# A change to a kernel

A Trainium2 kernel in raw Bass for eight cores. Each change is traced through the code before it is run; then its result is given, and at the end why.

## The inputs

From the reference program:

~~~python
D_MODEL = 2048
BATCH = 16
SEQ = 2048
DEPTH = 2
WIDTH_POOL = D_MODEL // 4
WIDTH_CONV = (3 * D_MODEL) // 8
WIDTH_SGU = D_MODEL - WIDTH_POOL - WIDTH_CONV
POOL_WINDOWS = (2, 4, 8, 16)
N_POOL_GROUPS = len(POOL_WINDOWS)
POOL_GROUP_DIM = WIDTH_POOL // N_POOL_GROUPS
CONV_WIDTH = 31
N_SGU_HEADS = 6
SGU_HEAD_DIM = WIDTH_SGU // N_SGU_HEADS
CHUNK = 128
D_FF = 4 * D_MODEL
IN_WIDTH = WIDTH_POOL + 2 * WIDTH_CONV + 2 * WIDTH_SGU
N_MOD = 6
LN_EPS = 1e-5
ALPHA = (2.0 * DEPTH) ** 0.25
BETA = (8.0 * DEPTH) ** -0.25
MOD_INIT = 0.5
kernel_name = 'hybrid_pool_conv_sgu_deepnorm_block'
def setup_inputs(seed: int = 0) -> dict:
    key = jax.random.key(seed)
    ks = jax.random.split(key, 24)
    f32 = jnp.float32
    nrm = lambda k, shape, s: jax.random.normal(k, shape, f32) * s
    L, D = DEPTH, D_MODEL
    return {
        'x': nrm(ks[0], (BATCH, SEQ, D), 1.0),
        'c': nrm(ks[1], (BATCH, D), 1.0),
        'w_mod': nrm(ks[2], (L, D, N_MOD * D), MOD_INIT * D ** -0.5),
        'b_mod': nrm(ks[3], (L, N_MOD * D), 0.02),
        'w_in': nrm(ks[4], (L, D, IN_WIDTH), D ** -0.5),
        'w_pool': nrm(ks[5], (L, N_POOL_GROUPS, POOL_GROUP_DIM, POOL_GROUP_DIM), POOL_GROUP_DIM ** -0.5),
        'ls_pool': 1.0 + nrm(ks[6], (L, WIDTH_POOL), 0.02),
        'conv_w': nrm(ks[7], (L, CONV_WIDTH, WIDTH_CONV), CONV_WIDTH ** -0.5),
        'conv_b': nrm(ks[8], (L, WIDTH_CONV), 0.02),
        'ln_conv_g': 1.0 + nrm(ks[9], (L, WIDTH_CONV), 0.02),
        'ln_conv_b': nrm(ks[10], (L, WIDTH_CONV), 0.02),
        'w_sgu': nrm(ks[11], (L, N_SGU_HEADS, CHUNK, CHUNK), CHUNK ** -0.5),
        'b_sgu': 1.0 + nrm(ks[12], (L, N_SGU_HEADS, CHUNK), 0.02),
        'ln_sgu_g': 1.0 + nrm(ks[13], (L, WIDTH_SGU), 0.02),
        'ln_sgu_b': nrm(ks[14], (L, WIDTH_SGU), 0.02),
        'w_out': nrm(ks[15], (L, D, D), BETA * D ** -0.5),
        'ln_mix_g': 1.0 + nrm(ks[16], (L, D), 0.02),
        'ln_mix_b': nrm(ks[17], (L, D), 0.02),
        'w_ff1': nrm(ks[18], (L, D, D_FF), D ** -0.5),
        'w_ff2': nrm(ks[19], (L, D_FF, D), BETA * D_FF ** -0.5),
        'ln_ff_g': 1.0 + nrm(ks[20], (L, D), 0.02),
        'ln_ff_b': nrm(ks[21], (L, D), 0.02),
    }
~~~

## The kernel

This version passes the check below. Parts that the changes do not touch are left out, as marked.

~~~python
import numpy as np
import concourse.bass as bass
import concourse.mybir as mybir
from concourse.bass_utils import run_bass_kernel_spmd
from contextlib import ExitStack
F32 = mybir.dt.float32
BF16 = mybir.dt.bfloat16
U8 = mybir.dt.uint8
I32 = mybir.dt.int32
AF = mybir.ActivationFunctionType
ALU = mybir.AluOpType
D = 2048
KC = 16
T = 512
L_ALL = 2
SEQ = 2048
UE = 4096
ZE = 4096
CE = 2560
KE = 2048
NCV = 12
PIECE = 2048
NPIECE = 8
SPARE = {"v": (8,), "c": (12,), "k": (16,), "f": (20, 24, 28, 32, 36, 40)}
ALPHA = (2.0 * L_ALL) ** 0.25
EPS = 1e-5
EPSM = EPS / (ALPHA * ALPHA)
NCORES = 8
NGC = 192
NMU = NGC // 2
U_A, U_GV, U_ZU, U_OUT, U_F1, U_F2 = 0, 2, 8, 11, 19, 51
NU = 83
NSU = 56
NPASS = 4
NHX = 4
COL = {1: 0, 2: 1, 5: 2, 6: 3, 7: 4, 3: 5, 4: 6}
PPN = (("lncg", 6), ("lncb", 6), ("lnsg", 6), ("lnsb", 6), ("ls", 4),
       ("lnmg", 16), ("lnmb", 16), ("lnfg", 16), ("lnfb", 16), ("cb", 48))
NPP = L_ALL * sum(n for _, n in PPN)
HALO = 4
HW = 64 + HALO
SHM, S1M, GMA, SHF, S1F, GFA = range(6)
NBANK = 6
SUMB, SQB = 6, 7
class Sem:
    def __init__(self, h):
        self.h, self.n = h, 0
class Events:
    def __init__(self, old):
        self.old, self.new = old, {}
    def up(self, sem, by, *names):
        sem.n += by
        for name in names:
            assert name not in self.new, name
            self.new[name] = (sem.h, sem.n)
        return sem.h, by
    def at(self, name):
        if self.old is None:
            return None
        return self.old[name]
class Engine:
    def __init__(self, e, ev):
        self.e, self.ev, self.seen = e, ev, {}
    def wait_ge(self, name):
        got = self.ev.at(name)
        if got is not None and self.seen.get(got[0].name, 0) < got[1]:
            self.e.wait_ge(got[0], got[1])
            self.seen[got[0].name] = got[1]
class Plan:
    def __init__(self, npair):
        self.npair = npair
        self.raw = []
        self.units = []
        self.begin, self.end = {}, {}
        self.rr = 0
        self.uses = [0] * NBANK
        self.turns = {}
        self.f = 0
        self.ln = 0
        self.held = {}
        self.windows, self.shut = [], {}
    def lend(self, part, *names):
        self.windows.append([part, len(self.raw), names, None, None])
    def take_back(self, part, key):
        w = [w for w in self.windows if w[0] == part][-1]
        w[3:] = [len(self.raw), key]
        self.shut.setdefault(key, [])
    def bank(self):
        i = self.rr % NBANK
        self.rr += 1
        self.uses[i] += 1
        return i, self.uses[i]
    def turn(self, buf, *names):
        was = self.turns.get(buf, ())
        self.turns[buf] = names
        return was
    def unit(self, kind, g, store=False):
        i = len(self.units)
        self.units.append((kind, g, store))
        self.begin.setdefault(len(self.raw), []).append(i)
        return i
    def done(self, i, *names):
        self.end.setdefault(len(self.raw), []).append((i, names))
    def add(self, *step):
        self.raw.append(step)
# ... lines 106 to 173 left out
    def __init__(self, items, s0, s1):
        self.items, self.s0, self.s1, self.done = items, s0, s1, 0
    def pump(self, i):
        want = len(self.items) * (i + 1 - self.s0) / float(self.s1 - self.s0)
        while self.done < len(self.items) and self.done < want:
            self.items[self.done]()
            self.done += 1
    def flush(self):
        while self.done < len(self.items):
            self.items[self.done]()
            self.done += 1
def make_plan(npair):
    P = Plan(npair)
    NP_ = L_ALL * npair
    def mod(u):
        i = P.unit("m", u)
        P.done(i, ("mod_pe", u))
        P.add("mod", u, i, P.bank())
    def stat(n, sub, b, oc, pos):
        si = pos % 2
        sqt = (si, P.turn(("sq", si), ("acq", n, sub, b, pos))) if pos > 0 else None
        prev = P.first.get(b)
        if pos == 0:
            P.first[b] = oc
        P.add("stat", n, sub, b, oc, pos, prev, sqt)
    P.first = {}
    def stats():
        i = P.ln
        P.ln += 1
        return i, P.turn("stat", ("ln_last", i)), P.turn(("t", 0), ("recip", i))
    def main_ln(n, sub, b, extra):
        idx = []
        def begin():
            idx.append(stats())
        items = [lambda: None, lambda: (begin(), P.add("sa", n, sub, b, idx[0])),
                 lambda: P.add("sb", idx[0], float(D), 1), lambda: None, lambda: P.add("sc", idx[0][0])]
        for kc in range(KC):
            items.append(lambda kc=kc: P.add("norm", n, sub, b, kc, idx[0][0]))
            if extra[kc] is not None:
                items.append(extra[kc])
        return items
    def ln_mix(n, b):
        return main_ln(n, 0, b, [lambda kc=kc: P.add("h", n, 1, b, kc) for kc in range(KC)])
    def ln_ff(n, b):
        extra = [None] * KC
        for q in range(4):
            extra[q * 4 + 3] = lambda q=q: P.add("park", n, b, q)
        return main_ln(n, 1, b, extra)
    def hstream(n):
        def ld(i):
            P.add("hld", n, i, P.turn(("hx", i % NHX), ("h", n, 0, i // KC, i % KC)))
        def use(i):
            P.add("huse", n, i)
            if i + NHX < 2 * KC:
                ld(i + NHX)
        return [lambda: [ld(i) for i in range(NHX)]] + [lambda i=i: use(i) for i in range(2 * KC)]
    def plain_ff(n):
        return n % npair == 0
    def pair(n):
# ... lines 233 to 235 left out
        ticks, att, bgs = [], {}, []
        def at(t, fn):
            att.setdefault(t, []).append(fn)
        def held(key, kind, g, begin):
            if begin:
                P.held[key] = P.unit(kind, g)
            return P.held[key]
        def gate(b, c):
            i = held("in", "w", l * NU + U_GV + c, b == 0)
            P.add("gate", n, b, c, i, P.bank(), P.turn(("ft", b), ("val", n, b, c)))
        def val(b, c):
            i = P.held["in"]
            if b == 1:
                P.done(i, ("val_pe", n, 1, c))
            P.add("val", n, b, c, i, P.bank(), P.turn(("hp", b), ("hs", n, b, c)))
        def cload(u):
            keep = 1 if l == 0 else 0
            P.add("cload", n, u, "cast" if p <= keep else "load", p == keep)
        def conv(u):
            P.add("conv", n, u, P.bank(), P.turn(("co", u % 2), ("cs", n, u)))
            if u + 2 < NCV:
                cload(u + 2)
        def csq(b, c):
            P.add("csq", n, b, c, P.turn(("hp", c % 2), ("cstat", n, b, c)))
        cln = {}
        def cstats(b, c):
            if c == 0:
                cln[b] = stats()
            P.add("cstat", n, b, c, cln[b])
        def conv_ln(b):
            def two(c):
                for k in (c, c + 1):
                    P.add("cnorm", n, b, k, cln[b][0], P.turn(("at", k % 2), ("silu", n, b, k)))
                for k in (c, c + 1):
                    P.add("silu", n, b, k)
            return [lambda: P.add("sb", cln[b], 768.0, 0), lambda: None, lambda: P.add("sc", cln[b][0])] + [
                lambda c=c: two(c) for c in range(0, 6, 2)]
        def pool(b, g):
            i = held("in", "w", l * NU + U_A + g // 2, g % 2 == 0 and b == 0)
            if g % 2 == 1 and b == 1:
                P.done(i, ("a_pe", n, b, g))
            P.add("a", n, b, g, i, P.bank(), P.turn(("at", b), ("pooled", n, b, g), ("ahalo", n, b, g)),
                  P.turn(("ft", 0), ("pooled", n, b, g)), P.turn(("ft", 1), ("pooled", n, b, g)))
        def zv(b, tb, i3):
            i = held("z", "z", l * 3 + i3, b == 0 and tb == 0)
            if b == 1 and tb == 3:
                P.done(i, ("zv_pe", n, b, tb, i3))
            P.add("zv", n, b, tb, i3, i, P.bank())
        def zu(b, h):
            i = held("in", "w", l * NU + U_ZU + h // 2, h % 2 == 0 and b == 0)
            if h % 2 == 1 and b == 1:
                P.done(i, ("zu_pe", n, b, h))
            P.add("zu", n, b, h, i, P.bank())
        def out(b, oc, begin, end):
            i = held("out", "w", l * NU + U_OUT + oc // 2, begin)
            if end:
                P.done(i, ("out_pe", n, b, oc))
            bank = P.bank()
            P.add("out", n, b, oc, i, bank)
            P.add("resid", n, 0, b, oc, bank, 0, True)
            stat(n, 0, b, oc, oc)
        def ff1(b, q, i, half, unit, names):
            j = half * 8 + i
            f = P.f % 2
            P.f += 1
            if names:
                P.done(unit, ("ff1_pe", n, q, b, j), *names[1:])
            P.add("ff1", n, q, b, j, half, unit, P.bank(), f, P.turn(("ft", f), ("f", n, q, b, j)))
        def ff2(b, q, i, half, unit, names):
            oc = half * 8 + i
            if names:
                P.done(unit, ("ff2_pe", n, q, b, oc), *names[1:])
            bank = P.bank()
            P.add("ff2", n, q, b, oc, half, unit, bank)
            P.add("resid", n, 1, b, oc, bank, q, q == NPASS - 1)
            if q == NPASS - 1:
                stat(n, 1, b, oc, 2 * i + half)
        def prep(su, unit):
            P.add("prep", l, su, unit, su % 2, P.turn(("st", su % 2), ("sstored", l, su)))
        def ff1_plain(q):
            def tick(i, b, half, begin, end):
                g = l * NU + U_F1 + q * 8 + i
                kind = "w" if q == 0 else "f"
                unit = held("ff", kind, g, begin)
                su = (q - 1) * 8 + i
                ff1(b, q, i, half, unit, end and ((0,) if q == 0 else (0, ("astored", l, su), ("prep", l, su))))
                if begin and q > 0:
                    prep(su, unit)
                if q == 0 and not plain and b == 1 and half == 1:
                    P.add("fcomb", n, q, i)
# ... lines 326 to 334 left out
        def ff2_plain(q):
            def tick(i, k):
                b, half = k % 2, k // 2
                g = l * NU + U_F2 + q * 8 + i
                su = 24 + q * 8 + i
                unit = held("ff", "f", g, k == 0)
                ff2(b, q, i, half, unit, (0, ("astored", l, su), ("prep", l, su)) if k == 3 else None)
                if k == 0:
                    prep(su, unit)
            for i in range(8):
                for k in range(4):
                    ticks.append(lambda i=i, k=k: tick(i, k))
        class Block:
            def __init__(self, typ, q, i):
                self.typ, self.q, self.i = typ, q, i
                self.su = (q - 1) * 8 + i if typ == 1 else 24 + q * 8 + i
                self.key = (n, typ, q, i)
# ... lines 352 to 383 left out
        def chain(blocks):
            order = []
            for k, blk in enumerate(blocks):
                order += [(blk, 2), (blk, 5)]
                if k:
                    order += [(blocks[k - 1], 7), (blocks[k - 1], 6)]
                order += [(blk, 1), (blk, 4), (blk, 3)]
            order += [(blocks[-1], 7), (blocks[-1], 6)]
            for blk, m in order:
                ticks.append(lambda blk=blk, m=m: blk.product(m))
# ... lines 394 to 414 left out
                        at(49 + 2 * tb + b, lambda b=b, tb=tb: P.add("zfin", n, b, tb))
        for h in range(6):
            for b in range(2):
                ticks.append(lambda b=b, h=h: zu(b, h))
                at(57 + 2 * h + b, lambda b=b, h=h: P.add(
                    "sgu", n, b, h, P.bank(), P.turn(("ft", b), ("sgu", n, b, h))))
        for c in range(6):
            at(36 + c, lambda c=c: csq(0, c))
            at(37 + c, lambda c=c: cstats(0, c))
            at(53 + c, lambda c=c: csq(1, c))
            at(54 + c, lambda c=c: cstats(1, c))
        assert len(ticks) == 68
        bgs.append(Bg(conv_ln(0), 43, 52))
        bgs.append(Bg(conv_ln(1), 60, 69))
        if n == 0:
            for oc in range(KC):
                for b in range(2):
                    ticks.append(lambda b=b, oc=oc: out(b, oc, oc % 2 == 0 and b == 0, oc % 2 == 1 and b == 1))
            at(99, lambda: [f() for f in ln_mix(n, 0)])
        else:
            for b in range(2):
                for oc in range(KC):
                    ticks.append(lambda b=b, oc=oc: out(b, oc, oc % 2 == 0, oc % 2 == 1))
# ... lines 438 to 495 left out
    P.nt = P.nr = 0
# ... lines 497 to 506 left out
        for kc in range(KC):
# ... lines 508 to 514 left out
def build_program(npair):
    P = make_plan(npair)
    steps = P.steps()
    old = None
    for _ in range(2):
        nc, old = emit(npair, P, steps, old)
    return nc
def emit(npair, P, steps, old):
    nc = bass.Bass("TRN2", target_bir_lowering=False, dynamic_dma_scratch_size=4096)
    ntile = 2 * npair
    def dram(name, shape, dt, kind):
        return nc.dram_tensor(name, shape, dt, kind=kind).ap()
# ... lines 527 to 543 left out
    ev = Events(old)
    es = ExitStack()
    with es:
        def sem(name):
            return Sem(es.enter_context(nc.semaphore(name)))
        pe, act, dve, pool, sp = (Engine(e, ev) for e in (nc.tensor, nc.scalar, nc.vector, nc.gpsimd, nc.sync))
        pe_done, act_done, dve_done, pool_done = (sem(f"{x}_done") for x in ("pe", "act", "dve", "pool"))
# ... lines 551 to 568 left out
        ARENA = 225088
        arena = es.enter_context(nc.sbuf_tensor("arena", [128, ARENA], U8))[:, :]
        psum = es.enter_context(nc.psum_tensor("ps", [128, 8 * 512], F32))[:, :]
        banks = [psum[:, i * 512:(i + 1) * 512] for i in range(8)]
        cur = [0]
        def alloc(nbytes):
            lo = (cur[0] + 63) // 64 * 64
            cur[0] = lo + nbytes
            assert cur[0] <= ARENA, cur[0]
            return lo
        def view(lo, dt, n):
            return arena[:, lo:lo + n * (4 if dt in (F32, I32) else 2)].bitcast(dt)
        XO = [alloc(32768) for _ in range(2)]
        HO = [alloc(16384) for _ in range(2)]
# ... lines 583 to 587 left out
        YO = [alloc(16384) for _ in range(2)]
        HGO = [alloc(48 * HW * 2) for _ in range(2)]
        assert HGO[1] - HGO[0] == 48 * HW * 2
        VGO = [alloc(1024) for _ in range(2)]
        ATO = [alloc(528 * 4) for _ in range(2)]
        HPO = [alloc(1024) for _ in range(2)]
        COO = [alloc(1024) for _ in range(2)]
        assert cur[0] <= end_f
        cur[0] = end_f
        VLO = [HX0, HX0 + 6144]
        WKO = HX0 + 13312
        RG = alloc(NPIECE * PIECE)
        sq = [view(alloc(2048), F32, 512) for _ in range(2)]
        ACO = alloc(8192)
        acc = [view(ACO, F32, 512), view(ACO + 4096, F32, 512)]
        acq = [view(ACO + 2048, F32, 512), view(ACO + 6144, F32, 512)]
        rbuf = [view(ACO + 2048 * i, F32, 512) for i in range(4)]
        CVO = [HX0 + 8192, ACO - 2048]
        tb_ = [view(alloc(2048), F32, 512) for _ in range(2)]
        tmpa = tb_[0]
        ft = [view(alloc(528 * 4), F32, 528) for _ in range(2)]
# ... lines 609 to 631 left out
        yT = [view(o, BF16, KC * T).rearrange("p (k t) -> p k t", t=T) for o in YO]
        fT = [view(F0 + b * 16384, BF16, KC * T).rearrange("p (k t) -> p k t", t=T) for b in range(2)]
        hX = [view(HX0 + m * 8192, BF16, 8 * T).rearrange("p (k t) -> p k t", t=T) for m in range(3)]
        fX = [view(FX0 + m * 8192, BF16, 8 * T).rearrange("p (k t) -> p k t", t=T) for m in range(3)]
        hx_in_buf = [view(HX0 + 16384 + i * 2048, F32, T) for i in range(NHX)]
        cvw = [view(o, BF16, CE) for o in CVO]
        sums = [view(FX0 + i * 10240, BF16, 5120).rearrange("p (m t) -> p m t", t=1024) for i in range(2)]
        hg = view(HGO[0], BF16, 2 * 48 * HW).rearrange("p (b g t) -> p b g t", b=2, t=HW)
        vln = [view(o, BF16, 4 * 768).rearrange("p (b f) -> p b f", f=768) for o in VLO]
        aT = [view(o, F32, 528) for o in ATO]
        hp = [view(o, BF16, 512) for o in HPO]
        co = [view(o, BF16, 512) for o in COO]
        ppo, o = {}, 0
        for nm, cnt in PPN:
            ppo[nm] = (o, cnt)
            o += L_ALL * cnt
        def ppv(nm, l, i0=0, cnt=1):
            o_, per = ppo[nm]
            return pp[:, o_ + l * per + i0:o_ + l * per + i0 + cnt]
        def dsc(m, l, kc, b):
            a = ((l * 6 + m) * 16 + kc) * 2 + b
            return der[:, a:a + 1]
        def mod_at(m, l, kc):
            return ("mod", l * 48 + m * 8 + kc // 2)
        def home(p):
            return RG + p * PIECE if p < NPIECE else HX0 + (p - 8) * PIECE if p < 20 else F0 + (p - 20) * PIECE
        def slot(i, dt, lo, cnt):
            return view(home(P.place[i][0]) + lo, dt, cnt)
        def cbuf(u):
            return u % 2
        def ff1_last(n):
            return ("ff1_pe", n, NPASS - 1, 1, 15) if n % npair == 0 else ("prod", 6, n, 1, NPASS - 1, 7)
        def ff2_last(n):
            return ("ff2_pe", n, NPASS - 1, 1, 15) if n % npair == 0 else ("prod", 6, n, 2, NPASS - 1, 7)
        def operand(m, plain, extra, k):
            if m in (1, 6, 7):
                return extra[(1, 6, 7).index(m)][:, k, :]
            return plain[{2: 0, 5: 1, 4: 0, 3: 1}[m]][:, k + (8 if m in (5, 4) else 0), :]
        def cell(what, i):
            return {"11": (0, i), "12": (1, i), "21": (0, i + 8), "22": (1, i + 8)}[what]
        def vg(b, tb, i3):
            return view((YO[b] + 10240 + tb * 1024, HGO[b] + tb * 1024, VGO[b])[i3], F32, 256)
        def x_rows(n, b):
            return (b * npair + n % npair) * 128
        def pe_program():
            e = pe.e
            def take(bank):
                if bank[1] > 1:
                    pe.wait_ge(("free", bank[0], bank[1] - 1))
                return banks[bank[0]]
            for s in steps:
# ... lines 683 to 729 left out
                elif k == "cstat":
# ... lines 731 to 737 left out
                    names = [("cstat", n, b, c)] + ([("stats", ln)] if c == 5 else [])
                    e.matmul(banks[SQB], lhsT=oneb, rhs=hp[c % 2], start=(c == 0), stop=(c == 5)).then_inc(
                        *ev.up(pe_done, 1, *names))
                elif k == "sa":
# ... lines 742 to 746 left out
                    pe.wait_ge(("acq", n, sub, b, KC - 1))
                    e.matmul(banks[SQB], lhsT=onef, rhs=acq[b], start=True, stop=True).then_inc(
                        *ev.up(pe_done, 1, ("stats", ln), ("sa", n, sub, b)))
                elif k == "pmm":
# ... lines 751 to 753 left out
                    pe.wait_ge(("pooled", n, b, g))
                    e.matmul(ps, lhsT=wpb[:, g, :], rhs=yT[b][:, g, :], start=True, stop=True).then_inc(
                        *ev.up(pe_done, 1, ("full", *bank), ("pmm_pe", n, b, g)))
                elif k == "zv":
# ... lines 758 to 775 left out
                elif k == "out":
                    _, n, b, oc, i, bank = s
                    ps = take(bank)
                    pe.wait_ge(("unit", i))
                    wv = slot(i, BF16, (oc % 2) * 4096, 2048)
                    for kc in range(KC):
                        if kc < 4:
                            pe.wait_ge(("ypool", n, b, kc))
                        elif kc < 10:
                            pe.wait_ge(("silu", n, b, kc - 4))
                        else:
                            pe.wait_ge(("sgu", n, b, kc - 10))
                        m = e.matmul(ps, lhsT=wv[:, kc * 128:kc * 128 + 128], rhs=yT[b][:, kc, :], start=(kc == 0),
                                     stop=(kc == KC - 1))
                    m.then_inc(*ev.up(pe_done, 1, ("full", *bank), ("out_pe", n, b, oc)))
                elif k == "ff1":
                    _, n, q, b, j, half, i, bank, _, _ = s
                    ps = take(bank)
                    pe.wait_ge(("unit", i))
# ... lines 795 to 810 left out
                elif k == "prod":
# ... lines 812 to 815 left out
                    else:
                        ps = banks[bank[0]]
                        if m == 4:
                            pe.wait_ge(("sb", *key))
                        elif m == 3:
                            pe.wait_ge(("g", *key))
# ... lines 822 to 843 left out
        def act_program():
            e = act.e
            def h_op(n, sub, b, kc, src):
                l = n // npair
                msc, msh = ((S1M, SHM), (S1F, SHF))[sub]
                act.wait_ge(mod_at(msc, l, kc))
                act.wait_ge(mod_at(msh, l, kc))
                if sub == 1:
                    act.wait_ge(("zu_pe", n, b, 5))
                elif n > 0:
                    act.wait_ge(ff1_last(n - 1))
                names = [("h", n, sub, b, kc)]
                e.activation(out=hT[b][:, kc, :], in_=src, func=AF.Identity, scale=dsc(msc, l, kc, b),
                             bias=dsc(msh, l, kc, b)).then_inc(*ev.up(act_done, 1, *names))
            for s in steps:
# ... lines 859 to 878 left out
                elif k == "gate":
                    _, n, b, c, i, bank, was = s
                    act.wait_ge(("full", *bank))
                    for w in was:
                        act.wait_ge(w)
                    e.activation(out=ft[b][:, 0:T], in_=banks[bank[0]], func=AF.Sigmoid).then_inc(
                        *ev.up(act_done, 1, ("gate", n, b, c), ("free", *bank)))
                elif k == "a":
# ... lines 887 to 890 left out
                    act.wait_ge(("athalo", n, b, g))
                    e.activation(out=aT[b][:, 16:528], in_=banks[bank[0]], func=AF.Copy).then_inc(
                        *ev.up(act_done, 1, ("a", n, b, g), ("free", *bank)))
                elif k == "pmm":
# ... lines 895 to 897 left out
                    e.activation(out=yT[b][:, g, :], in_=banks[bank[0]], func=AF.Identity,
                                 scale=ppv("ls", n // npair, g), bias=0.0).then_inc(
                        *ev.up(act_done, 1, ("ypool", n, b, g), ("free", *bank)))
                elif k == "csq":
                    _, n, b, c, was = s
                    act.wait_ge(("ycload", n, b, c))
                    for w in was:
                        act.wait_ge(w)
                    e.activation(out=hp[c % 2], in_=yT[b][:, 4 + c, :], func=AF.Square).then_inc(
                        *ev.up(act_done, 1, ("csq", n, b, c)))
                elif k == "sb":
                    _, (ln, _, twas), nf, ec = s
                    act.wait_ge(("stats", ln))
                    for w in twas:
                        act.wait_ge(w)
                    e.activation(out=tmpa, in_=banks[SUMB], func=AF.Square, scale=1.0 / nf).then_inc(
                        *ev.up(act_done, 1, ("musq", ln)))
                    act.wait_ge(("var", ln))
                    act.wait_ge("cst")
                    e.activation(out=tmpa, in_=tmpa, func=AF.Sqrt, bias=cst[:, ec:ec + 1], scale=1.0).then_inc(
                        *ev.up(act_done, 1, ("std", ln)))
                elif k == "silu":
                    _, n, b, c = s
                    l = n // npair
                    act.wait_ge(("cnorm", n, b, c))
                    e.activation(out=yT[b][:, 4 + c, :].rearrange("q (s p) -> q p s", p=8),
                                 in_=aT[c % 2][:, 0:T].rearrange("q (p s) -> q p s", s=64), func=AF.Silu,
                                 scale=ppv("lncg", l, c), bias=ppv("lncb", l, c)).then_inc(
                        *ev.up(act_done, 1, ("silu", n, b, c)))
                elif k == "norm":
                    _, n, sub, b, kc, ln = s
                    l = n // npair
                    gn, bn = (("lnmg", "lnmb"), ("lnfg", "lnfb"))[sub]
                    act.wait_ge(("norm", n, sub, b, kc))
                    act.wait_ge("consts_in")
                    e.activation(out=xT[b][:, kc, :], in_=xT[b][:, kc, :], func=AF.Identity, scale=ppv(gn, l, kc),
                                 bias=ppv(bn, l, kc)).then_inc(*ev.up(act_done, 1, ("aff", n, sub, b, kc)))
                elif k == "park":
                    _, n, b, q = s
# ... lines 937 to 942 left out
                elif k == "zv":
# ... lines 944 to 947 left out
                    if i3 == 2 and tb > 0:
                        act.wait_ge(("zfin", n, b, tb - 1))
                    e.activation(out=vg(b, tb, i3), in_=banks[bank[0]][:, 0:256], func=AF.Gelu).then_inc(
                        *ev.up(act_done, 1, ("zv", n, b, tb, i3), ("free", *bank)))
                elif k == "zfin":
                    _, n, b, tb = s
                    sm = small[b * 4 + tb]
                    act.wait_ge(("vshift", n, b, tb))
                    act.wait_ge(("conv_pe", n, NCV - 2))
                    for w in P.shut[("vln", n)]:
                        act.wait_ge(w)
                    if n in (1, npair):
                        act.wait_ge(("ckept", n // npair, NCV - 2))
                    for i3 in range(3):
                        act.wait_ge(("zv", n, b, tb, i3))
                        names = [("zfin", n, b, tb)] if i3 == 2 else []
                        e.activation(out=vln[b][:, tb, i3 * 256:(i3 + 1) * 256], in_=vg(b, tb, i3), func=AF.Identity,
                                     scale=sm[:, 21:22], bias=sm[:, 22:23]).then_inc(*ev.up(act_done, 1, *names))
                elif k == "zu":
                    _, n, b, h, i, bank = s
                    act.wait_ge(("full", *bank))
                    act.wait_ge(("zfin", n, b, min(h, 3)))
                    e.activation(out=yT[b][:, 10 + h, :], in_=banks[bank[0]], func=AF.Gelu).then_inc(
                        *ev.up(act_done, 1, ("zu", n, b, h), ("free", *bank)))
                elif k == "stat":
                    _, n, sub, b, oc, pos, prev, sqt = s
                    act.wait_ge(("xf", n, sub, b, oc))
                    if pos == 0:
                        if n > 0 or sub > 0:
                            act.wait_ge(("sa", n, 0, b) if sub else ("sa", n - 1, 1, b))
                        e.activation(out=acq[b], in_=xT[b][:, oc, :], func=AF.Square).then_inc(
                            *ev.up(act_done, 1, ("sq", n, sub, b, 0)))
                    else:
                        for w in sqt[1]:
                            act.wait_ge(w)
                        e.activation(out=sq[sqt[0]], in_=xT[b][:, oc, :], func=AF.Square).then_inc(
                            *ev.up(act_done, 1, ("sq", n, sub, b, pos)))
                elif k == "ff1":
                    _, n, q, b, j, half, i, bank, f, was = s
                    act.wait_ge(("full", *bank))
                    for w in was:
                        act.wait_ge(w)
                    e.activation(out=ft[f][:, 0:T], in_=banks[bank[0]], func=AF.Square).then_inc(
                        *ev.up(act_done, 1, ("f_sq", n, q, b, j)))
                elif k == "e_sb":
                    _, key, bank, t, was = s
                    act.wait_ge(("prod", 2, *key))
                    for w in was:
                        act.wait_ge(w)
                    e.activation(out=tb_[t], in_=banks[bank[0]], func=AF.Copy).then_inc(
                        *ev.up(act_done, 1, ("sb", *key)))
                elif k == "e1":
                    _, what, key, bank, t, r, was = s
                    b, j = cell(what, key[3])
                    if what in ("21", "12"):
                        act.wait_ge(("prod", 4 if what == "21" else 3, *key))
                        for w in was:
                            act.wait_ge(w)
                        e.activation(out=rbuf[r], in_=banks[bank[0]], func=AF.Relu).then_inc(
                            *ev.up(act_done, 1, ("read", what, *key)))
                        act.wait_ge(("read", what, *key))
                    else:
                        act.wait_ge(("sum", what, *key))
                        e.activation(out=rbuf[r], in_=rbuf[r], func=AF.Relu).then_inc(
                            *ev.up(act_done, 1, ("relu", what, *key)))
                        act.wait_ge(("relu", what, *key))
                    e.activation(out=fT[b][:, j, :], in_=rbuf[r], func=AF.Square).then_inc(
                        *ev.up(act_done, 1, ("f1", what, *key)))
            for q in range(8):
                act.wait_ge(("park", L_ALL * npair - 1, q // 4, q % 4))
        def dve_program():
            e = dve.e
            def ins(i, *names):
                i.then_inc(*ev.up(dve_done, 1, *names))
            for s in steps:
# ... lines 1023 to 1061 left out
                elif k == "mod":
# ... lines 1063 to 1068 left out
                    e.scalar_tensor_tensor(
                        out=der[:, a:a + 4].rearrange("p (c b) -> p c b", b=2),
                        in0=banks[bank[0]][:, 0:4].rearrange("p (c b) -> p c b", b=2), scalar=sc,
                        in1=bmd[:, 2 * u:2 * u + 2].unsqueeze(2).to_broadcast([128, 2, 2]),
                        op0=ALU.mult, op1=ALU.add).then_inc(*ev.up(dve_done, 1, ("mod", u), ("free", *bank)))
                elif k == "val":
                    _, n, b, c, i, bank, was = s
                    dve.wait_ge(("full", *bank))
                    dve.wait_ge(("gate", n, b, c))
                    for w in was:
                        dve.wait_ge(w)
                    e.tensor_tensor(out=hp[b].rearrange("q (p s) -> q s p", s=64),
                                    in0=banks[bank[0]].rearrange("q (s p) -> q s p", p=8),
                                    in1=ft[b][:, 0:T].rearrange("q (s p) -> q s p", p=8), op=ALU.mult).then_inc(
                        *ev.up(dve_done, 1, ("val", n, b, c), ("free", *bank)))
                elif k == "conv":
                    _, n, u, bank, was = s
                    dve.wait_ge(("full", *bank))
                    for w in was:
                        dve.wait_ge(w)
                    e.tensor_tensor(out=co[u % 2].rearrange("q (g t) -> q g t", t=128),
                                    in0=banks[bank[0]].rearrange("q (g t) -> q g t", t=128),
                                    in1=ppv("cb", n // npair, u * 4, 4).unsqueeze(2).to_broadcast([128, 4, 128]),
                                    op=ALU.add).then_inc(*ev.up(dve_done, 1, ("conv", n, u), ("free", *bank)))
                elif k == "sb":
                    _, (ln, _, _), nf, ec = s
                    dve.wait_ge(("stats", ln))
                    dve.wait_ge(("musq", ln))
                    e.scalar_tensor_tensor(out=tmpa, in0=banks[SQB], scalar=1.0 / nf, in1=tmpa, op0=ALU.mult,
                                           op1=ALU.subtract).then_inc(*ev.up(dve_done, 1, ("var", ln)))
                elif k == "sc":
                    _, ln = s
                    dve.wait_ge(("std", ln))
                    e.reciprocal(out=banks[SQB], in_=tmpa).then_inc(*ev.up(dve_done, 1, ("recip", ln)))
                elif k == "cnorm":
                    _, n, b, c, ln, was = s
                    f = c % 2
                    for w in was:
                        dve.wait_ge(w)
                    e.scalar_tensor_tensor(out=aT[f][:, 0:T], in0=banks[SUMB], scalar=-1.0 / 768.0,
                                           in1=yT[b][:, 4 + c, :], op0=ALU.mult, op1=ALU.add).then_inc(
                        *ev.up(dve_done, 1, ("cmean", n, b, c)))
                    dve.wait_ge(("recip", ln))
                    dve.wait_ge(("cmean", n, b, c))
                    names = [("cnorm", n, b, c)] + ([("ln_last", ln)] if c == 5 else [])
                    e.tensor_tensor(out=aT[f][:, 0:T], in0=banks[SQB], in1=aT[f][:, 0:T], op=ALU.mult).then_inc(
                        *ev.up(dve_done, 1, *names))
                elif k == "a":
                    _, n, b, g, i, bank, _, was0, was1 = s
                    for w in was0 + was1:
                        dve.wait_ge(w)
                    dve.wait_ge(("a", n, b, g))
                    w, c, i2, src = 2 << g, 1, 0, aT[b]
                    while c < w:
                        dst = ft[i2 % 2]
# ... lines 1124 to 1131 left out
                    e.scalar_tensor_tensor(out=yT[b][:, g, :], in0=src[:, 16:528], scalar=1.0 / w,
                                           in1=aT[b][:, 16:528], op0=ALU.mult, op1=ALU.subtract).then_inc(
                        *ev.up(dve_done, 1, *names))
                    if edge:
                        dve.wait_ge("invc")
                        e.tensor_tensor(out=sm2, in0=src[:, 16:32], in1=invc[:, g * 16:(g + 1) * 16],
                                        op=ALU.mult).then_inc(*ev.up(dve_done, 1, ("pedge", n, b, g)))
                        dve.wait_ge(("pedge", n, b, g))
                        e.tensor_tensor(out=yT[b][:, g, 0:16], in0=sm2, in1=aT[b][:, 16:32],
# ... lines 1141 to 1153 left out
                elif k == "zfin":
# ... lines 1155 to 1157 left out
                    e.tensor_scalar(out=sm[:, 22:23], in0=sm[:, 18:19], scalar1=sm[:, 21:22], scalar2=-1.0,
                                    op0=ALU.mult, op1=ALU.mult).then_inc(*ev.up(dve_done, 1, ("vshift", n, b, tb)))
                elif k == "sgu":
                    _, n, b, h, bank, was = s
# ... lines 1162 to 1347 left out
        def pool_program():
            e = pool.e
            for s in steps:
# ... lines 1351 to 1358 left out
                elif k == "consts":
# ... lines 1360 to 1362 left out
                    e.affine_select(out=w3, in_=w3, pattern=[[0, 6], [1, 128]], compare_op=ALU.is_ge, fill=0.0,
                                    base=0, channel_multiplier=-1).then_inc(*ev.up(pool_done, 1, ("wsm", n)))
                    pool.wait_ge(("wsm", n))
                    e.tensor_copy(out=wmt.rearrange("p a t -> p (a t)"), in_=wsm).then_inc(
                        *ev.up(pool_done, 1, ("wmt", n)))
                    e.tensor_copy(out=wpb.rearrange("p a t -> p (a t)"), in_=wpf).then_inc(
                        *ev.up(pool_done, 1, ("wpb", n)))
                elif k == "hghalo":
                    _, n = s
                    for w in P.shut.get(("hg", n), ()):
                        pool.wait_ge(w)
                    if n > 0:
                        pool.wait_ge(ff2_last(n - 1))
                        if (n - 1) % npair == 0:
                            pool.wait_ge(("sstored", (n - 1) // npair, NSU - 1))
                            pool.wait_ge(("sstored", (n - 1) // npair, NSU - 2))
                        if n % npair:
                            pool.wait_ge(("hgsave", n - 1))
                    for b in range(2):
                        if n % npair == 0:
                            m = e.memset(hg[:, b, :, 0:HALO], 0.0)
                        else:
                            m = e.tensor_copy(out=hg[:, b, :, 0:HALO], in_=hhalo[:, b])
                        m.then_inc(*ev.up(pool_done, 1, ("hghalo", n, b)))
                elif k == "hgsave":
                    _, n = s
                    pool.wait_ge(("hghalo", n, 1))
                    for b in range(2):
                        for c in range(6):
                            pool.wait_ge(("hgload", n, b, c))
                        names = [("hgsave", n)] if b == 1 else []
                        e.tensor_copy(out=hhalo[:, b], in_=hg[:, b, :, HW - HALO:HW]).then_inc(
                            *ev.up(pool_done, 1, *names))
                elif k == "a":
                    _, n, b, g, i, bank, was, _, _ = s
                    for w in was:
                        pool.wait_ge(w)
                    if n % npair == 0:
                        m = e.memset(aT[b][:, 0:16], 0.0)
                    else:
                        pool.wait_ge(("ahalo", n - 1, b, g))
                        m = e.tensor_copy(out=aT[b][:, 0:16], in_=ahalo[:, b, g])
                    m.then_inc(*ev.up(pool_done, 1, ("athalo", n, b, g)))
                    pool.wait_ge(("a", n, b, g))
                    e.tensor_copy(out=ahalo[:, b, g], in_=aT[b][:, 512:528]).then_inc(
                        *ev.up(pool_done, 1, ("ahalo", n, b, g)))
                elif k == "zv":
                    _, n, b, tb, i3, i, bank = s
                    if i3 == 2:
                        sm = small[b * 4 + tb]
                        pool.wait_ge("cst")
                        pool.wait_ge(("vvar", n, b, tb))
                        e.tensor_tensor(out=sm[:, 21:22], in0=sm[:, 20:21], in1=cst[:, 2:3], op=ALU.pow).then_inc(
                            *ev.up(pool_done, 1, ("vrstd", n, b, tb)))
                elif k == "stat":
                    _, n, sub, b, oc, pos, prev, sqt = s
                    if pos > 0:
                        if pos == 1 and (n > 0 or sub > 0):
                            pool.wait_ge(("sa", n, 0, b) if sub else ("sa", n - 1, 1, b))
                        if pos > 1:
                            pool.wait_ge(("acc", n, sub, b, pos - 1))
                        pool.wait_ge(("xf", n, sub, b, oc))
                        e.tensor_tensor(out=acc[b], in0=xT[b][:, prev, :] if pos == 1 else acc[b],
                                        in1=xT[b][:, oc, :], op=ALU.add).then_inc(
                            *ev.up(pool_done, 1, ("acc", n, sub, b, pos)))
                        pool.wait_ge(("sq", n, sub, b, pos))
                        if pos > 1:
                            pool.wait_ge(("acq", n, sub, b, pos - 1))
                        e.tensor_tensor(out=acq[b], in0=acq[b], in1=sq[sqt[0]], op=ALU.add).then_inc(
                            *ev.up(pool_done, 1, ("acq", n, sub, b, pos)))
# ... lines 1433 to 1541 left out
def _chunk_a(W, col):
    return W[:, col:col + 128].reshape(16, 128, 128).transpose(1, 0, 2).reshape(128, 2048)
# ... lines 1544 to 1585 left out
    def pch(a, n):
        return f(a).reshape(L_ALL, n, 128).transpose(2, 0, 1).reshape(128, -1)
# ... lines 1588 to 1597 left out
def _tile(x):
    B, S_, D_ = x.shape
    return np.ascontiguousarray(x.reshape(B, S_ // T, T, KC, 128).transpose(0, 1, 4, 3, 2).reshape(-1, KC * T))
def _untile(y, S_):
    return y.reshape(-1, S_ // T, 128, KC, T).transpose(0, 1, 4, 3, 2).reshape(-1, S_, D)
def _maps(inputs, ncores):
    x = np.asarray(inputs["x"], dtype=np.float32)
    sh, cT = _prep_shared(inputs)
    maps = []
    for r in range(ncores):
        m = dict(sh)
        m["x"] = _tile(x[2 * r:2 * r + 2])
        m["c2"] = np.ascontiguousarray(cT[:, :, 2 * r:2 * r + 2].reshape(128, 32))
        maps.append(m)
    return maps
def kernel(**inputs):
    B, S_, D_ = inputs["x"].shape
    maps = _maps(inputs, NCORES)
    nc = build_program(S_ // T)
    res = run_bass_kernel_spmd(nc, maps, core_ids=list(range(NCORES)))
    return np.concatenate([_untile(np.asarray(res.results[r]["y"], dtype=np.float32), S_)
                           for r in range(NCORES)], axis=0)
~~~

## The check

Each version is built for the chip and then run in the instruction-level simulator with its race detector on. The run must end, and the outputs must be finite and agree with the reference within bounds. A version can fail by a data race, a semaphore race, a deadlock, NaN or inf, wrong values, a read of memory that it has not written, or a refusal by the build. The simulator fills memory that was never written with NaN and refuses most reads of bytes that still belong to an earlier tile.

## Change 1, to the kernel above

~~~diff
--- before.py
+++ after.py
@@ -263,13 +263,16 @@
                 cln[b] = stats()
             P.add("cstat", n, b, c, cln[b])
         def conv_ln(b):
-            def two(c):
-                for k in (c, c + 1):
-                    P.add("cnorm", n, b, k, cln[b][0], P.turn(("at", k % 2), ("silu", n, b, k)))
-                for k in (c, c + 1):
+            def three(c):
+                for k in range(c, c + 3):
+                    P.add("cnorm", n, b, k, cln[b][0], P.turn(("at" if k < 2 else "cn", k), ("sperm", n, b, k)))
+            def silu(c):
+                for k in range(c, c + 3):
                     P.add("silu", n, b, k)
-            return [lambda: P.add("sb", cln[b], 768.0, 0), lambda: None, lambda: P.add("sc", cln[b][0])] + [
-                lambda c=c: two(c) for c in range(0, 6, 2)]
+            return [lambda: P.add("sb", cln[b], 768.0, 0), lambda: None, lambda: P.add("sc", cln[b][0]),
+                    lambda: three(0), lambda: three(3), lambda: silu(0)] + [
+                lambda k=k: P.add("sperm", n, b, k) for k in range(3)] + [lambda: silu(3)] + [
+                lambda k=k: P.add("sperm", n, b, k) for k in range(3, 6)]
         def pool(b, g):
             i = held("in", "w", l * NU + U_A + g // 2, g % 2 == 0 and b == 0)
             if g % 2 == 1 and b == 1:
@@ -421,11 +424,11 @@
         for c in range(6):
             at(36 + c, lambda c=c: csq(0, c))
             at(37 + c, lambda c=c: cstats(0, c))
-            at(53 + c, lambda c=c: csq(1, c))
+            at(51 + c, lambda c=c: csq(1, c))
             at(54 + c, lambda c=c: cstats(1, c))
         assert len(ticks) == 68
-        bgs.append(Bg(conv_ln(0), 43, 52))
-        bgs.append(Bg(conv_ln(1), 60, 69))
+        bgs.append(Bg(conv_ln(0), 43, 55))
+        bgs.append(Bg(conv_ln(1), 60, 68))
         if n == 0:
             for oc in range(KC):
                 for b in range(2):
@@ -639,6 +642,7 @@
         hg = view(HGO[0], BF16, 2 * 48 * HW).rearrange("p (b g t) -> p b g t", b=2, t=HW)
         vln = [view(o, BF16, 4 * 768).rearrange("p (b f) -> p b f", f=768) for o in VLO]
         aT = [view(o, F32, 528) for o in ATO]
+        cnb = [aT[0][:, 0:T], aT[1][:, 0:T]] + rbuf
         hp = [view(o, BF16, 512) for o in HPO]
         co = [view(o, BF16, 512) for o in COO]
         ppo, o = {}, 0
@@ -782,7 +786,7 @@
                         if kc < 4:
                             pe.wait_ge(("ypool", n, b, kc))
                         elif kc < 10:
-                            pe.wait_ge(("silu", n, b, kc - 4))
+                            pe.wait_ge(("sperm", n, b, kc - 4))
                         else:
                             pe.wait_ge(("sgu", n, b, kc - 10))
                         m = e.matmul(ps, lhsT=wv[:, kc * 128:kc * 128 + 128], rhs=yT[b][:, kc, :], start=(kc == 0),
@@ -920,10 +924,8 @@
                     _, n, b, c = s
                     l = n // npair
                     act.wait_ge(("cnorm", n, b, c))
-                    e.activation(out=yT[b][:, 4 + c, :].rearrange("q (s p) -> q p s", p=8),
-                                 in_=aT[c % 2][:, 0:T].rearrange("q (p s) -> q p s", s=64), func=AF.Silu,
-                                 scale=ppv("lncg", l, c), bias=ppv("lncb", l, c)).then_inc(
-                        *ev.up(act_done, 1, ("silu", n, b, c)))
+                    e.activation(out=cnb[c], in_=cnb[c], func=AF.Silu, scale=ppv("lncg", l, c),
+                                 bias=ppv("lncb", l, c)).then_inc(*ev.up(act_done, 1, ("silu", n, b, c)))
                 elif k == "norm":
                     _, n, sub, b, kc, ln = s
                     l = n // npair
@@ -973,6 +975,8 @@
                     _, n, sub, b, oc, pos, prev, sqt = s
                     act.wait_ge(("xf", n, sub, b, oc))
                     if pos == 0:
+                        if sub == 0:
+                            act.wait_ge(("sperm", n, 1, 5))
                         if n > 0 or sub > 0:
                             act.wait_ge(("sa", n, 0, b) if sub else ("sa", n - 1, 1, b))
                         e.activation(out=acq[b], in_=xT[b][:, oc, :], func=AF.Square).then_inc(
@@ -1075,12 +1079,8 @@
                     _, n, b, c, i, bank, was = s
                     dve.wait_ge(("full", *bank))
                     dve.wait_ge(("gate", n, b, c))
-                    for w in was:
-                        dve.wait_ge(w)
-                    e.tensor_tensor(out=hp[b].rearrange("q (p s) -> q s p", s=64),
-                                    in0=banks[bank[0]].rearrange("q (s p) -> q s p", p=8),
-                                    in1=ft[b][:, 0:T].rearrange("q (s p) -> q s p", p=8), op=ALU.mult).then_inc(
-                        *ev.up(dve_done, 1, ("val", n, b, c), ("free", *bank)))
+                    e.tensor_tensor(out=ft[b][:, 0:T], in0=banks[bank[0]], in1=ft[b][:, 0:T], op=ALU.mult).then_inc(
+                        *ev.up(dve_done, 1, ("gated", n, b, c), ("free", *bank)))
                 elif k == "conv":
                     _, n, u, bank, was = s
                     dve.wait_ge(("full", *bank))
@@ -1102,16 +1102,17 @@
                     e.reciprocal(out=banks[SQB], in_=tmpa).then_inc(*ev.up(dve_done, 1, ("recip", ln)))
                 elif k == "cnorm":
                     _, n, b, c, ln, was = s
-                    f = c % 2
                     for w in was:
                         dve.wait_ge(w)
-                    e.scalar_tensor_tensor(out=aT[f][:, 0:T], in0=banks[SUMB], scalar=-1.0 / 768.0,
+                    if n in (1, npair):
+                        dve.wait_ge(("ckept", n // npair, NCV - 1))
+                    e.scalar_tensor_tensor(out=cnb[c], in0=banks[SUMB], scalar=-1.0 / 768.0,
                                            in1=yT[b][:, 4 + c, :], op0=ALU.mult, op1=ALU.add).then_inc(
                         *ev.up(dve_done, 1, ("cmean", n, b, c)))
                     dve.wait_ge(("recip", ln))
                     dve.wait_ge(("cmean", n, b, c))
                     names = [("cnorm", n, b, c)] + ([("ln_last", ln)] if c == 5 else [])
-                    e.tensor_tensor(out=aT[f][:, 0:T], in0=banks[SQB], in1=aT[f][:, 0:T], op=ALU.mult).then_inc(
+                    e.tensor_tensor(out=cnb[c], in0=banks[SQB], in1=cnb[c], op=ALU.mult).then_inc(
                         *ev.up(dve_done, 1, *names))
                 elif k == "a":
                     _, n, b, g, i, bank, _, was0, was1 = s
@@ -1406,6 +1407,20 @@
                     pool.wait_ge(("a", n, b, g))
                     e.tensor_copy(out=ahalo[:, b, g], in_=aT[b][:, 512:528]).then_inc(
                         *ev.up(pool_done, 1, ("ahalo", n, b, g)))
+                elif k == "val":
+                    _, n, b, c, i, bank, was = s
+                    pool.wait_ge(("gated", n, b, c))
+                    for w in was:
+                        pool.wait_ge(w)
+                    e.tensor_copy(out=hp[b].rearrange("q (p s) -> q p s", s=64),
+                                  in_=ft[b][:, 0:T].rearrange("q (s p) -> q p s", p=8)).then_inc(
+                        *ev.up(pool_done, 1, ("val", n, b, c)))
+                elif k == "sperm":
+                    _, n, b, c = s
+                    pool.wait_ge(("silu", n, b, c))
+                    e.tensor_copy(out=yT[b][:, 4 + c, :].rearrange("q (s p) -> q s p", p=8),
+                                  in_=cnb[c].rearrange("q (p s) -> q s p", s=64)).then_inc(
+                        *ev.up(pool_done, 1, ("sperm", n, b, c)))
                 elif k == "zv":
                     _, n, b, tb, i3, i, bank = s
                     if i3 == 2:
~~~

### Trace

1. The diff, hunk by hunk.
 - `conv_ln`: normalised chunks go to six buffers. Turns are ("at",0), ("at",1) and ("cn",2..5), each ended by `sperm`. There are 13 background items.
 - Schedule: `csq(1,c)` moves from 53+c to 51+c. The Bg ranges become 43–55 and 60–68.
 - `cnb`: two aT views plus `rbuf[0..3]`.
 - PE `out` waits on `sperm` instead of `silu`.
 - ACT `silu` works in place on `cnb[c]`, with no permutation.
 - ACT `stat` at pos 0, sub 0 gains a wait on ("sperm", n, 1, 5).
 - DVE `val` multiplies in place into `ft[b]`, signals `gated` and frees the bank.
 - DVE `cnorm` writes `cnb[c]`, with a `ckept` wait for n in (1, npair).
 - Pool gains `val` (ft to hp) and `sperm` (cnb to yT).

2. `rbuf[i]` lies at ACO+2048·i, so rbuf 0..3 are acc[0], acq[0], acc[1], acq[1]. Can a statistic overwrite a chunk still in use? Bg(60,68) reaches 13·8/8 = 13 items at tick 67, and the first `out` is tick 68. Pool therefore has every `sperm` of the pair queued before its first acc write. That write waits for `xf`, and each `sperm` has waited for its `silu`. ACT's acq write waits for ("sperm", n, 1, 5), the last in Pool order and the highest count. Per partition the same Q7 core does the `sperm` read and the later acc write, in its own order. This side closes on `act.wait_ge(("sperm", n, 1, 5))` and the tick count.

3. Can cnorm write rbuf while earlier data there is live? `cvw[1]` starts at ACO-2048 and has 2560·2 = 5120 bytes, reaching ACO+3072, so it overlaps rbuf[0] and half of rbuf[1]. DVE's `sb` precedes cnorm and waits for ("stats", ln), the PE event of cstat c=5. That event needs `ycload` of chunk 5. The step tying `ycload` to convolution unit 11 is in omitted lines. The DMA that saves the weights is covered by the new wait on ("ckept", n // npair, NCV - 1); its producer is also omitted. The previous pair's acc and acq are read by `sa`, and `stats()` chains each normalisation to ("ln_last", i) of the one before. No visible access conflicts.

4. `csq(1,c)` now runs three ticks ahead of `cstat(1,c)` with only two hp buffers. Does ACT wait on a PE instruction that needs ACT? csq(1,2) at tick 53 waits for cstat(1,0) at tick 54. csq(1,3) at 54 waits for cstat(1,1) at 55, csq(1,4) at 55 for cstat(1,2) at 56, and csq(1,5) at 56 for cstat(1,3) at 57. Before those, the printed lines give PE zv, zu and the first sgu. With six banks, zv at tick 55 reuses a bank that ACT emptied around tick 49. The first sgu, at tick 57, takes its vln from zfin(0,3) at tick 55; that `at` is registered before the csq loop, so ACT reaches it before csq(1,4). cstat(1,0) needs ln_last of b=0, produced by item 4 of 13, at about tick 47. No cycle appears in the printed lines.

5. Buffer rotation of the gate path. ACT writes ft[b]; DVE waits for `gate` and the full bank, and multiplies in place. One PSUM and one SBUF input, both full width, is legal on the Vector engine. Pool then waits for ("gated", n, b, c) and the hp turn. The ft turn still ends with ("val", n, b, c), now signalled by Pool after its read, so ACT's next gate is held. The bank is freed at `gated`, after its only remaining reader. Pool touches SBUF only, which matters because the Trainium skill's PSUM page says GpSimd cannot access PSUM. The synchronisation holds.

6. Does the new Pool `val` perform the permutation that the removed instruction did? The removed lines wrote `hp[b].rearrange("q (p s) -> q s p", s=64)` from `"q (s p) -> q s p"`, p=8. Both sides had shape [128, 64, 8]. Element (s, p) came from offset 8s+p and went to offset 64p+s. For example input 1 (s=0, p=1) went to 64, and input 8 (s=1, p=0) went to 1.

7. The new lines are `out=hp[b].rearrange("q (p s) -> q p s", s=64)` and `in_=ft[b][:, 0:T].rearrange("q (s p) -> q s p", p=8)`. The output walks [8, 64] with steps 64 and 1, offsets 0, 1, 2, …, 511. The input walks [64, 8] with steps 8 and 1, also 0, 1, 2, …, 511. Each view splits the axis and leaves the order alone. Trip 0 copies 0 to 0, trip 1 copies 1 to 1 (needed: 64), trip 8 copies 8 to 8 (needed: 1), trip 256 copies 256 to 256 (needed: 32), and trip 511 copies 511 to 511. Both have 512 elements per partition, so the counts agree. The copy is the identity with a cast to bf16, though the two views have different logical shapes.

8. Could another changed line supply the missing permutation? DVE `gated` writes `ft[b][:, 0:T]` from the bank in plain order. The `hs` store from hp is in omitted lines and outside the diff, so it still expects phase-major data (p, then s). With SEQ-ordered data in its place, the hg tile would mix phases: time index 1 is read as phase 0, s=1, which is time 8. The 31-tap convolution then acts on the wrong time samples for every n, b and c.

9. `sperm` for comparison. The output `"q (s p) -> q s p"`, p=8, walks 0..511. The input `"q (p s) -> q s p"`, s=64, has steps 1 and 64. Both are [128, 64, 8], and offset 64p+s goes to 8s+p, exactly what the removed `silu` did. The in-place silu is elementwise with per-partition scale and bias, so this path is right. PE's `out` waits on it by name.

10. Weighing. Step 7's fault lies in the added copy itself and is met on every schedule. All its bytes are written and finite, and its waits are sound, so it produces no race and no NaN. The convolution branch supplies 768 of the 2048 channels entering `out`, so scrambled time there would be far beyond a rounding error. The differing shapes [128, 8, 64] and [128, 64, 8] leave a refusal by the builder possible, but no printed line shows such a check, and element counts match. The forecast is wrong values, with a build refusal second.

Verdict before the run: it gives wrong values (chance of passing: 4 in 100).

### Result

The version failed with a data race.

~~~text
RaceCondition: Single-core race (core 0)
WRITE(arena) without proper synchronization with prior op READ(arena) which is Pool instruction #413, but this WRITE is only synchronized with Pool instructions through #407.
Prior Instruction I-82363 :  PL TensorCopy out=[dt.bfloat16@arena_set+72704:[[112544, 128], [1, 512]]] in=[dt.float32@arena_set+50176:[[56272, 128], [1, 64], [64, 8]]]  update:S[pool_done]++1
Current Instruction I-82377 :  PL TensorTensor out=[dt.float32@arena_set+50176:[[56272, 128], [1, 512]]] in=[dt.float32@arena_set:[[56272, 128], [1, 512]], dt.float32@arena_set+512:[[56272, 128], [1, 512]]] op=AluOpType.add  update:S[pool_done]++1
~~~

## Why change 1 failed

Another version passed the same check. Against the failing version:

~~~diff
--- before.py
+++ after.py
@@ -1434,6 +1434,8 @@
                     if pos > 0:
                         if pos == 1 and (n > 0 or sub > 0):
                             pool.wait_ge(("sa", n, 0, b) if sub else ("sa", n - 1, 1, b))
+                        if pos == 1 and sub == 0:
+                            pool.wait_ge(("sperm", n, 1, 5))
                         if pos > 1:
                             pool.wait_ge(("acc", n, sub, b, pos - 1))
                         pool.wait_ge(("xf", n, sub, b, oc))
~~~

The message pairs a Pool read with a later Pool write at the same arena offset, 50176 in fp32. The write is `stat` at pos 1: `out=acc[b]`, with inputs at arena+0 and arena+512, the first two chunks of `xT[0]`, so b=0. The read is the `sperm` copy of `cnb[2]`, which the change makes `rbuf[0]`, the same bytes as `acc[0]`.

The copy is that of b=1. `ACO` at byte 200704 puts `end_f` at 180224, and the copy's output, byte 145408, is `yT[b][:, 6, :]` with `YO[b]` at 139264. Were that `YO[0]`, `YO` and `HGO` alone would end at 185088, past `end_f`, which the assert forbids. For b=0 the chain `xf`, then PE `out`, which waits for ("sperm", n, 0, 5), already orders the write. For n > 0, where every b=0 `out` tick precedes the first of b=1, nothing carries b=1's copies to it; at n = 0 the ticks alternate, and PE's first b=1 `out` has already waited for them. The new `act.wait_ge(("sperm", n, 1, 5))` guards ACT's `acq` write. Pool meets its effect only through its wait for `sq`, which stands after the `acc` addition. Hence Pool is synchronized only through #407, while the read is #413.

The deciding rule comes from the message: Pool program order does not count as ordering. The repair's two lines make Pool wait for b=1's last `sperm`, its highest count, before the pos 1 write, which removes the report.

On a chip the pair should be harmless: both operands start at partition 0 with 128 partitions, and the Trainium skill's GPSIMD page says core k starts N+1 once its share of N is finished. The added wait satisfies the checker rather than curing a chip fault; not run on a chip.

The trace in hindsight. Step 2 reached the right pair and closed it wrongly. It relied on "the same Q7 core does the `sperm` read and the later acc write, in its own order", and cited an ACT wait that stands before a different write. It assumed that the checker accepts Pool's own order. The printed code argued against that: `stat` has Pool wait for ("acc", n, sub, b, pos - 1), its own earlier result. Listing the waits ahead of the pos 1 `acc` write gives only `sa` and `xf`.

Step 6 reads the removed lines correctly, but steps 7 and 8 and the forecast of step 10 rest on a misreading in step 7. The added input view, `in_=ft[b][:, 0:T].rearrange("q (s p) -> q p s", p=8)`, walks [8, 64] with steps 1 and 8, not [64, 8] with steps 8 and 1. Both views are [128, 8, 64]; offset 8s+p goes to 64p+s, as in the removed instruction. There is no second fault, and the passing version keeps that copy.

Step 4 is also slightly off: `three(3)`, which gives `ln_last` for b=0, is the fifth item, queued at tick 46. Its conclusion is unaffected.

To carry over. When a change lays new buffers over an accumulator, list for each engine's first rewrite the semaphore waits that precede it, same-engine Pool reads included; a wait on another engine counts only if a chain carries it ahead of that write.
